# A change to a kernel

A Trainium2 kernel in Tile for eight cores. Each change is traced through the code before it is run; then its result is given, and at the end why.

## The inputs

From the reference program:

~~~python
D_MODEL = 1024
BATCH = 1
SEQ = 2048
DEPTH = 1
N_META = 16
GRID_W = 64
HEAD_DIM = 128
N_Q_HEADS = 4
N_KV_HEADS = 2
Q_GROUP = N_Q_HEADS // N_KV_HEADS
ATTN_W = N_Q_HEADS * HEAD_DIM
KV_W = N_KV_HEADS * HEAD_DIM
N_FOURIER_GROUPS = 4
FOURIER_GROUP_W = 128
FOURIER_W = N_FOURIER_GROUPS * FOURIER_GROUP_W
MIX_W = ATTN_W + FOURIER_W
IN_PROJ_W = ATTN_W + 2 * KV_W + FOURIER_W
D_FF = 4 * D_MODEL
Q_BLOCK = 128
ROPE_THETA = 10000.0
ROPE_AXIS_DIM = HEAD_DIM // 2
RMS_EPS = 1e-6
kernel_name = 'hymba_axial_gqa_fnet_encoder_block'
_drawn_inputs = setup_float32
def setup_float32(seed: int = 0) -> dict:
    key = jax.random.key(0)
    ks = jax.random.split(key, 16)
    f32 = jnp.float32
    def gain(k, shape):
        return 1.0 + 0.02 * jax.random.normal(k, shape, f32)
    x = jax.random.normal(ks[0], (BATCH, SEQ, D_MODEL), f32)
    meta_tokens = jax.random.normal(ks[1], (N_META, D_MODEL), f32)
    g_mix = gain(ks[2], (DEPTH, D_MODEL))
    w_in = jax.random.normal(ks[3], (DEPTH, D_MODEL, IN_PROJ_W), f32) * D_MODEL ** -0.5
    g_q = gain(ks[4], (DEPTH, HEAD_DIM))
    g_k = gain(ks[5], (DEPTH, HEAD_DIM))
    w_fourier = jax.random.normal(ks[6], (DEPTH, N_FOURIER_GROUPS, FOURIER_GROUP_W, FOURIER_GROUP_W), f32) * FOURIER_GROUP_W ** -0.5
    g_attn_out = gain(ks[7], (DEPTH, ATTN_W))
    g_fourier_out = gain(ks[8], (DEPTH, FOURIER_W))
    w_out = jax.random.normal(ks[9], (DEPTH, MIX_W, D_MODEL), f32) * MIX_W ** -0.5
    g_mlp = gain(ks[10], (DEPTH, D_MODEL))
    w_up = jax.random.normal(ks[11], (DEPTH, D_MODEL, D_FF), f32) * D_MODEL ** -0.5
    w_down = jax.random.normal(ks[12], (DEPTH, D_FF, D_MODEL), f32) * D_FF ** -0.5
    g_final = gain(ks[13], (D_MODEL,))
    return {'x': x, 'meta_tokens': meta_tokens, 'g_mix': g_mix, 'w_in': w_in, 'g_q': g_q, 'g_k': g_k,
            'w_fourier': w_fourier, 'g_attn_out': g_attn_out, 'g_fourier_out': g_fourier_out, 'w_out': w_out,
            'g_mlp': g_mlp, 'w_up': w_up, 'w_down': w_down, 'g_final': g_final}
def setup_float32(seed=0):
    import zlib
    import numpy as np
    out = dict(_drawn_inputs(seed))
    spreads = {}
    factors = {'g_q': 5.227,
     'g_k': 4.577,
     'g_attn_out': 5.432,
     'g_fourier_out': 5.578,
     'g_mlp': 3.862,
     'g_final': 2.742}
    for name, (base, spread) in spreads.items():
        noise = np.random.default_rng([zlib.crc32(name.encode()), seed]).standard_normal(out[name].shape)
        drawn = base * np.exp(spread * noise) if base else spread * noise
        out[name] = __import__('jax').numpy.asarray(drawn.astype(out[name].dtype))
    for name, factor in factors.items():
        out[name] = (out[name] * factor).astype(out[name].dtype)
    return out
def setup_inputs():
    return {k: jnp.asarray(v).astype(jnp.bfloat16) for k, v in setup_float32(0).items()}
~~~

## The kernel

This version passes the check below.

~~~python
import math
import numpy as np
import concourse.bass as bass
from concourse import mybir
from concourse.replica_groups import CoreAddress, get_dma_mask_from_physical, logical_to_physical_core_id
BF = mybir.dt.bfloat16
F16 = mybir.dt.float16
F32 = mybir.dt.float32
AF = mybir.ActivationFunctionType
OP = mybir.AluOpType
AX = mybir.AxisListType
L = 2064
NM = 16
TOK = 256
EPS = 1e-6
KB = 1024
def input_shard_spec():
    return {
        "x": (None, ("core_a", "core_b", "hbm"), None),
        "w_fourier": (None, ("core_a", "core_b"), None, None),
    }
def _route(src, dst):
    s_, d_ = logical_to_physical_core_id(src), logical_to_physical_core_id(dst)
    a = CoreAddress.from_physical(d_)
    return (a.rid, a.pnc), get_dma_mask_from_physical(s_, d_)
def _rope_tables():
    inv = 10000.0 ** (-np.arange(0, 64, 2, dtype=np.float64) / 64)
    def tab(row, col):
        ar = inv[:, None] * row[None, :]
        ac = inv[:, None] * col[None, :]
        ang = np.concatenate([ar, ar, ac, ac], 0)
        return np.cos(ang), np.sin(ang)
    mc, ms = tab(np.full((NM,), -1.0), np.arange(NM, dtype=np.float64))
    real = np.zeros((8, 128, 2, TOK), np.float16)
    for c in range(8):
        t = np.arange(TOK) + c * TOK
        cc, ss = tab((t // 64).astype(np.float64), (t % 64).astype(np.float64))
        real[c, :, 0], real[c, :, 1] = cc, ss
    meta = np.stack([mc, ms], 1).astype(np.float16)
    return real, meta
def _dft_tables():
    main = np.zeros((2, 128, 2, 2, 4, 264))
    left = np.zeros((2, 5, 2, 2, 264))
    l = np.arange(517)
    wt = np.ones(517)
    wt[0] = wt[516] = 0.5
    for h in range(2):
        for par in range(2):
            k = 512 * h + 2 * np.arange(264) + par
            ang = 2 * np.pi * ((l[:, None] * k[None, :]) % L) / L
            for a, f in ((0, np.cos), (1, np.sin)):
                m = f(ang) * wt[:, None]
                main[h, :, a, par] = m[:512].reshape(4, 128, 264).transpose(1, 0, 2)
                left[h, :, a, par] = m[512:]
    return main.astype(np.float16).reshape(2, 128, 4224), left.astype(np.float16).reshape(2, 5, 1056)
def _small_consts():
    n = np.arange(128)
    ident = np.eye(128)
    R = np.zeros((128, 128))
    for d in range(128):
        if (d % 64) < 32:
            R[d + 32, d] = -1.0
        else:
            R[d - 32, d] = 1.0
    ang = 2 * np.pi * np.outer(n, n) / 128
    s = 1.0 / math.sqrt(128.0)
    return np.concatenate([ident, R, np.cos(ang) * s, np.sin(ang) * s], 1).astype(np.float16)
def kernel(tc, ins, outs):
    nc = tc.nc
    E = mybir.EngineType
    with tc.manual_schedule(engines={E.PE, E.SP, E.Pool}):
        _body(tc, nc, ins, outs)
def _body(tc, nc, ins, outs):
    real_tab, meta_tab = _rope_tables()
    d_rope = nc.inline_tensor(real_tab.reshape(8, 128, 2 * TOK), name="rope_real")
    cst_np = np.concatenate([_small_consts(), meta_tab.reshape(128, 32)], 1)
    d_cst = nc.inline_tensor(np.ascontiguousarray(cst_np), name="small_cst")
    dft_main, dft_left = _dft_tables()
    d_dft = nc.inline_tensor(dft_main, name="dft_main")
    d_dfl = nc.inline_tensor(dft_left, name="dft_left")
    def after(inst, dep):
        tc.add_manual_dep(
            inst.ins, dep.ins.name,
            mybir.DependencyInfo(mybir.DependencyClass.Sync, mybir.DependencyReason.DATA),
            reason="paced load")
    x_d = ins["x"][0]
    w_in = ins["w_in"][0].rearrange("(k p) c -> p k c", p=128)
    w_up = ins["w_up"][0].rearrange("(k p) f -> p k f", p=128)
    w_dn = ins["w_down"][0].rearrange("(c t p) d -> c p t d", p=128, t=4)
    w_o = ins["w_out"][0].rearrange("(k p) d -> p k d", p=128)
    out_d = outs[0][0].rearrange("(r b p) d -> b p r d", b=2, p=128)
    GR = [list(range(8))]
    SC = 1.0 / math.sqrt(128.0)
    with tc.sbuf_pool(name="main", bufs=1) as pool, \
            tc.psum_pool(name="ps", bufs=1) as psp, \
            nc.allow_low_precision(reason="fp16/bf16 operands with fp32 accumulation"):
        def T(off, shape, dt, name):
            return pool.tile(shape, dt, name=name, tag=name, offset=int(off))
        def P(bank, shape, dt, name, off=0):
            return psp.tile(shape, dt, name=name, tag=name, offset=int(bank * 2048 + off))
        wup = [T(i * 8 * KB, [128, 8, 512], BF, f"wup{i}") for i in range(8)]
        wkv = T(64 * KB, [128, 8, 512], BF, "wkv")
        wu = T(72 * KB, [128, 8, 512], BF, "wu")
        wq = T(80 * KB, [128, 8, 512], BF, "wq")
        dft = T(88 * KB, [128, 2, 2, 4, 264], F16, "dft")
        dfl = T(88 * KB + 8448, [5, 2, 2, 264], F16, "dfl")
        fe = T(99 * KB, [128, 1034], F16, "fe")
        fo = T(99 * KB + 2080, [128, 1034], F16, "fo")
        kva = [T(107 * KB + b * 8256, [128, 8, 516], F16, f"kva{b}") for b in range(2)]
        usend = T(123.5 * KB, [128, 8, 256], F16, "usend")
        um = T(127.5 * KB, [128, 16], F16, "um")
        B2 = 144 * KB
        ulr = T(B2, [128, 2048], F16, "ulr")
        tt = T(B2 + 4160, [128, 2, 2, 4, 128], F16, "tt")
        ttl = T(B2 + 8256, [5, 2, 2, 128], F16, "ttl")
        xT = T(B2 + 9280, [128, 8, 272], F16, "xT")
        B3 = 160 * KB
        xfq = [T(B3 + b * 4128, [128, 4, 257], F32, f"xf{b}") for b in range(2)]
        xb = T(B3 + 8256, [128, 2, 1024], BF, "xb")
        B3b = B3 + 8256 + 4096
        kvm = [T(B3b + b * 1056, [128, 516], F16, f"kvm{b}") for b in range(2)]
        QT = T(B3b + 2112, [128, 4, 256], F16, "QT")
        B4 = B3b + 2112 + 2048
        ysend = T(B4, [128, 8, 256], F16, "ysend")
        yall = T(B4 + 4 * KB, [128, 8, 256], F16, "yall")
        PT = [T(B4 + 8 * KB + i * 2 * KB, [128, 2, 512], BF, f"PT{i}") for i in range(4)]
        aT = T(B4 + 16 * KB, [128, 4, 256], F16, "aT")
        yT = T(B4 + 18 * KB, [128, 4, 256], F16, "yT")
        B5 = B4 + 20 * KB
        cst = T(B5, [128, 544], F16, "cst")
        tabs = T(B5 + 1088, [128, 2, 272], F16, "tabs")
        idb = T(B5 + 2176, [128, 128], BF, "idb")
        onb = T(B5 + 2432, [128, 128], BF, "onb")
        gst = T(B5 + 2688, [16, 128], BF, "gst")
        gT = T(B5 + 2944, [128, 26], F32, "gT")
        wf = T(B5 + 3072, [128, 128], BF, "wf")
        AB = T(B5 + 3328, [128, 2, 128], F16, "AB")
        gfin = T(B5 + 3840, [128, 1024], BF, "gfin")
        kmeta = T(B5 + 5888, [128, 2, 16], F16, "kmeta")
        gsq = T(B5 + 5952, [128, 2], BF, "gsq")
        sm = T(B5 + 5984, [128, 64], F32, "sm")
        vmeta = T(B5 + 6240, [16, 2, 130], F16, "vmeta")
        xm = T(B5 + 6784, [16, 1024], BF, "xm")
        oall = T(B5 + 8832, [128, 4, 2, 128], F16, "oall")
        ob_ = [oall[:, :, b, :] for b in range(2)]
        jk = T(123.5 * KB, [128, 512], BF, "jk")
        gst1 = T(B5 + 11008, [8, 128], BF, "gst1")
        gqk = T(B5 + 11264, [2, 128], BF, "gqk")
        flg = T(B5 + 10880, [128, 16], F32, "flg")
        flgb = T(B5 + 10944, [128, 1], BF, "flgb")
        flgi = T(B5 + 10976, [1, 1], mybir.dt.int32, "flgi")
        B6 = 128 * KB
        junk = T(B6 + 7 * KB + 512, [128, 1024], BF, "junk")
        hn = T(B6 + 2 * KB, [128, 2, 1024], F16, "hn")
        hnm = T(B6 + 6 * KB, [16, 1024], F16, "hnm")
        ident = cst[:, 0:128]
        Rm = cst[:, 128:256]
        Cc = cst[:, 256:384]
        Sc = cst[:, 384:512]
        xv = x_d.rearrange("(b p) d -> p b d", p=128)
        nc.sync.dma_start(out=xb[:, 0], in_=xv[:, 0])
        nc.scalar.dma_start(out=xb[:, 1], in_=xv[:, 1])
        nc.gpsimd.dma_start(out=xm[:], in_=ins["meta_tokens"][:, :])
        nc.sync.dma_start(out=gst1[0:8, :], in_=ins["g_mix"][0].rearrange("(k p) -> k p", p=128))
        nc.sync.dma_start(out=cst[:, 0:128], in_=d_cst[:, 0:128])
        nc.sync.dma_start(out=wkv[:, :, 0:256], in_=w_in[:, :, 512:768])
        nc.gpsimd.dma_start(out=gqk[0:1, :], in_=ins["g_q"][:, :])
        nc.gpsimd.dma_start(out=gqk[1:2, :], in_=ins["g_k"][:, :])
        nc.sync.dma_start(out=wkv[:, :, 256:512], in_=w_in[:, :, 768:1024])
        nc.sync.dma_start(out=cst[:, 128:544], in_=d_cst[:, 128:544])
        pid = nc.sync.partition_id()
        nc.sync.dma_start(out=tabs[:, :, 0:256], in_=d_rope[bass.ds(pid, 1), :, :].rearrange("o p (a t) -> p (o a) t", a=2))
        for q in range(2):
            nc.sync.dma_start(out=wq[:, 4 * q:4 * q + 4, :], in_=w_in[:, 4 * q:4 * q + 4, 0:512])
        nc.gpsimd.dma_start(out=gst[0:4, :], in_=ins["g_attn_out"][0].rearrange("(k p) -> k p", p=128))
        nc.gpsimd.dma_start(out=gst[4:8, :], in_=ins["g_fourier_out"][0].rearrange("(k p) -> k p", p=128))
        nc.gpsimd.dma_start(out=gst[8:16, :], in_=ins["g_mlp"][0].rearrange("(k p) -> k p", p=128))
        for q in range(2):
            nc.sync.dma_start(out=wu[:, 4 * q:4 * q + 4, :], in_=w_in[:, 4 * q:4 * q + 4, 1024:1536])
        nc.sync.dma_start(out=wf[:], in_=ins["w_fourier"][0, 0])
        pid_v = nc.vector.partition_id()
        pid_t = nc.tensor.partition_id()
        nc.vector.memset(sm[:], 0.0)
        epsT = sm[:, 63:64]
        nc.vector.memset(epsT, EPS)
        nc.scalar.activation(sm[:, 62:63], epsT, AF.Abs_reciprocal_sqrt, bias=epsT, scale=1.0)
        warm = T(B6, [128, 512], BF, "warm")
        nc.vector.memset(onb[:], 1.0)
        nc.vector.memset(warm[:], 0.0)
        pw = P(5, [128, 512], F32, "pw")
        for _ in range(7):
            nc.tensor.matmul(pw[:], onb[:], warm[:], start=True, stop=True)
        for b in range(2):
            nc.vector.memset(kvm[b][:, 256:516].rearrange("p (a f) -> p a f", f=130)[:, :, 128:130], 1.0)
        nc.vector.memset(vmeta[:, :, 128:130], 1.0)
        nc.vector.tensor_copy(out=idb[:], in_=ident)
        def rstd(dst, ss, n, p=128):
            nc.scalar.activation(dst, ss, AF.Abs_reciprocal_sqrt, bias=epsT[0:p], scale=1.0 / n)
        for b in range(2):
            nc.scalar.activation(junk[:], xb[:, b, :], AF.Square, accum_out=sm[:, b:b + 1])
            rstd(sm[:, 4 + b:5 + b], sm[:, b:b + 1], 1024)
            nc.vector.tensor_scalar(out=hn[:, b, :], in0=xb[:, b, :], scalar1=sm[:, 4 + b:5 + b], scalar2=None, op0=OP.mult)
        pg = P(7, [128, 8], BF, "pg")
        nc.tensor.transpose(pg[:], gst1[:], idb[0:8, 0:8])
        nc.vector.tensor_copy(out=gT[:, 0:8], in_=pg[:])
        g_mix, g_q, g_k = gT[:, 0:8], gT[:, 8:9], gT[:, 9:10]
        g_at, g_fo, g_ml = gT[:, 10:14], gT[:, 14:18], gT[:, 18:26]
        nc.scalar.activation(junk[0:16], xm[:], AF.Square, accum_out=sm[0:16, 2:3])
        rstd(sm[0:16, 6:7], sm[0:16, 2:3], 1024, 16)
        nc.vector.tensor_scalar(out=hnm[:], in0=xm[:], scalar1=sm[0:16, 6:7], scalar2=None, op0=OP.mult)
        for b in range(2):
            px = P(b, [128, 8, 128], F16, f"px{b}")
            for k in range(8):
                nc.tensor.transpose(px[:, k, :], hn[:, b, k * 128:(k + 1) * 128], ident)
            for q in range(2):
                ks = slice(4 * q, 4 * q + 4)
                nc.vector.tensor_tensor(out=xT[:, ks, b * 128:128 + b * 128], in0=px[:, ks, :],
                                        in1=g_mix[:, ks].unsqueeze(2).to_broadcast([128, 4, 128]), op=OP.mult)
        pxm = P(6, [128, 8, 16], F16, "pxm")
        def meta_transpose():
            for k in range(8):
                nc.tensor.transpose(pxm[:, k, :], hnm[:, k * 128:(k + 1) * 128], ident[0:16, 0:16])
            nc.vector.tensor_tensor(out=xT[:, :, 256:272], in0=pxm[:],
                                    in1=g_mix.unsqueeze(2).to_broadcast([128, 8, 16]), op=OP.mult)
        nshift = sm[:, 10:11]
        def shift_of_gains():
            pgq = P(7, [128, 2], BF, "pgq")
            nc.tensor.transpose(pgq[:], gqk[:], idb[0:2, 0:2])
            nc.vector.tensor_copy(out=gT[:, 8:10], in_=pgq[:])
            nc.vector.tensor_tensor(out=gsq[:], in0=gT[:, 8:10], in1=gT[:, 8:10], op=OP.mult)
        def shift_of_gains2():
            pgs = P(7, [128, 2], F32, "pgs")
            nc.tensor.matmul(pgs[:], onb[:], gsq[:], start=True, stop=True)
            nc.vector.memset(sm[:, 11:12], 0.5)
            nc.vector.tensor_copy(out=sm[:, 8:10], in_=pgs[:])
            nc.vector.tensor_scalar(out=nshift, in0=sm[:, 8:9], scalar1=sm[:, 9:10], scalar2=1.0 / (128.0 * 128.0), op0=OP.mult, op1=OP.mult)
            nc.gpsimd.tensor_tensor(out=nshift, in0=nshift, in1=sm[:, 11:12], op=OP.pow)
            nc.vector.tensor_scalar(out=nshift, in0=nshift, scalar1=-4.0, scalar2=None, op0=OP.mult)
        rhs_ = {}
        def st_(n):
            return 4 * n
        def rope_a(pp, n, g, idx, base):
            qg = T(base, [128, 2, n], F16, f"qg{idx}")
            sq = T(base + st_(n), [128, 2, n], BF, f"sq{idx}")
            nc.scalar.activation(sq[:], pp[:], AF.Square)
            nc.scalar.activation(qg[:], pp[:], AF.Copy, scale=g)
            return qg, sq, base
        def rope_b(st, n, tab, outs_, idx, pr, ps):
            qg, sq, base = st
            rh = T(base + 2 * st_(n), [128, 2, n], F16, f"rh{idx}")
            rhs_[idx] = rh
            t2 = T(base + 3 * st_(n), [128, 2, n], F16, f"t2{idx}")
            for j in range(2):
                nc.tensor.matmul(ps[:, j, :], onb[:], sq[:, j, :], start=True, stop=True)
            for j in range(2):
                nc.tensor.matmul(pr[:, j, :], Rm, qg[:, j, :], start=True, stop=True)
            nc.scalar.activation(rh[:], ps[:], AF.Abs_reciprocal_sqrt, bias=epsT, scale=1.0 / 128)
            cosb = tab[:, 0:1, :].to_broadcast([128, 2, n])
            sinb = tab[:, 1:2, :].to_broadcast([128, 2, n])
            nc.vector.tensor_tensor(out=t2[:], in0=pr[:], in1=sinb, op=OP.mult)
            nc.vector.tensor_tensor(out=qg[:], in0=qg[:], in1=cosb, op=OP.mult)
            nc.vector.tensor_tensor(out=qg[:], in0=qg[:], in1=t2[:], op=OP.add)
            for o_, sl in outs_:
                nc.vector.tensor_tensor(out=o_, in0=qg[:, :, sl], in1=rh[:, :, sl], op=OP.mult)
        ka = {}
        def kproj(b):
            n = 128 + 16 * b
            pk = P(2 + b, [128, 2, n], F32, f"pk{b}")
            for j in range(2):
                for k in range(8):
                    nc.tensor.matmul(pk[:, j, :], wkv[:, k, j * 128:(j + 1) * 128], xT[:, k, b * 128:b * 128 + n],
                                     start=(k == 0), stop=(k == 7))
            ka[b] = rope_a(pk, n, g_k, b, B6 + 10 * KB + b * 2 * KB)
        def vproj(b):
            pv = P(4 + b, [128, 256], F32, f"pv{b}")
            for k in range(8):
                nc.tensor.matmul(pv[:], xT[:, k, b * 128:128 + b * 128], wkv[:, k, 256:512],
                                 start=(k == 0), stop=(k == 7))
            nc.scalar.activation(kvm[b][:, 256:516].rearrange("p (a f) -> p a f", f=130)[:, :, 0:128], pv[:].rearrange("p (j d) -> p j d", j=2), AF.Copy)
        def krope(b):
            kb_ = kvm[b][:, 0:256].rearrange("p (j t) -> p j t", j=2)
            if b == 0:
                kp = P(6, [128, 2, 2, 128], F32, "kp0")
                rope_b(ka[0], 128, tabs[:, :, 0:128], [(kb_, slice(0, 128))], 0, kp[:, 0], kp[:, 1])
            else:
                pr = P(7, [128, 2, 144], F32, "kpr1")
                ps = P(2, [128, 2, 144], F32, "kps1")
                rope_b(ka[1], 144, tabs[:, :, 128:272], [(kb_, slice(0, 128)), (kmeta[:], slice(128, 144))], 1, pr, ps)
        pu = [P(2 + q, [128, 2, 256], F32, f"pu{q}") for q in range(2)]
        us = usend[:].rearrange("p (g h) t -> p g h t", h=2)
        def uproj(g):
            for k in range(8):
                nc.tensor.matmul(pu[g // 2][:, g % 2, :], wu[:, k, g * 128:(g + 1) * 128], xT[:, k, 0:256],
                                 start=(k == 0), stop=(k == 7))
        def u_out(q):
            gs = slice(2 * q, 2 * q + 2)
            nc.vector.tensor_copy(out=us[:, gs, 0, :], in_=pu[q][:])
            nc.vector.tensor_copy(out=us[:, gs, 1, :], in_=us[:, gs, 0, :])
        q_st = {}
        def qproj(q, between=None):
            pq = P(q, [128, 2, 256], F32, f"pq{q}")
            for j in range(2):
                h = 2 * q + j
                if j == 1 and between is not None:
                    between()
                for k in range(8):
                    nc.tensor.matmul(pq[:, j, :], wq[:, k, h * 128:(h + 1) * 128], xT[:, k, 0:256],
                                     start=(k == 0), stop=(k == 7))
            q_st[q] = rope_a(pq, 256, g_q, 2 + q, q * 4 * KB)
        def qrope(q):
            pr = P(4 + 2 * q, [128, 2, 256], F32, f"qpr{q}")
            ps = P(5 + 2 * q, [128, 2, 256], F32, f"qps{q}")
            rope_b(q_st[q], 256, tabs[:, :, 0:256], [(QT[:, 2 * q:2 * q + 2, :], slice(0, 256))], 2 + q, pr, ps)
        shift_of_gains()
        nc.vector.tensor_copy(out=tabs[:, :, 256:272], in_=cst[:, 512:544].rearrange("p (a t) -> p a t", a=2))
        kproj(0)
        meta_transpose()
        vproj(0)
        krope(0)
        kproj(1)
        shift_of_gains2()
        vproj(1)
        qproj(0, lambda: krope(1))
        qproj(1)
        pvm = P(3, [16, 256], F32, "pvm")
        for k in range(8):
            nc.tensor.matmul(pvm[:], xT[:, k, 256:272], wkv[:, k, 256:512], start=(k == 0), stop=(k == 7))
        nc.scalar.activation(vmeta[:, :, 0:128], pvm[:].rearrange("p (j d) -> p j d", j=2), AF.Copy)
        qrope(0)
        uproj(0)
        pg2 = P(7, [128, 16], BF, "pg2")
        nc.tensor.transpose(pg2[:], gst[:], idb[0:16, 0:16])
        nc.vector.tensor_copy(out=gT[:, 10:26], in_=pg2[:])
        uproj(1)
        u_out(0)
        qrope(1)
        pum = P(1, [128, 16], F32, "pum")
        for k in range(8):
            nc.tensor.matmul(pum[:], wu[:, k, bass.ds((pid_t // 2) * 128, 128)], xT[:, k, 256:272], start=(k == 0), stop=(k == 7))
        nc.scalar.activation(um[:], pum[:], AF.Copy)
        nc.scalar.activation(sm[:, 12:13], rhs_[3][:, 0, 0:1], AF.Exp)
        uproj(2)
        pab = P(0, [128, 2, 128], F32, "pab")
        nc.tensor.matmul(pab[:, 0, :], Cc, wf[:], start=True, stop=True)
        nc.tensor.matmul(pab[:, 1, :], Sc, wf[:], start=True, stop=True)
        nc.scalar.activation(AB[:], pab[:, 0:2, :], AF.Copy)
        uproj(3)
        u_out(1)
        with tc.collective(replica_groups=GR, shared_outs=[kva[0][:], kva[1][:], ulr[:]], sems=3) as cc:
            incs = [cc.remote_dma_broadcast_einops(kva[b][:], kvm[b][:], remote_sem=cc.sems[b], repeat="R p f -> S p R f")
                    for b in range(2)]
            incs.append(cc.remote_dma_broadcast_einops(ulr[:].rearrange("p (r t) -> p r t", r=8), usend[:],
                                                       remote_sem=cc.sems[2], rearrange="R p S f -> S p R f"))
            for s_, i_, t_ in zip(cc.sems, incs, (kva[0], kva[1], ulr)):
                cc.wait_inc(s_, i_, acquire=[t_[:]])
        fd = T(80 * KB, [128, 2, 2, 520], F16, "fd")
        def folds():
            for dst, op in ((fe, OP.add), (fo, OP.subtract)):
                nc.vector.tensor_tensor(out=dst[:, 16:1033], in0=ulr[:, 0:1017], in1=ulr[:, 1016:2033][:, ::-1], op=op)
                nc.vector.tensor_tensor(out=dst[:, 1:16], in0=um[:, 1:16], in1=ulr[:, 2033:2048][:, ::-1], op=op)
                nc.vector.tensor_tensor(out=dst[:, 0:1], in0=um[:, 0:1], in1=um[:, 0:1], op=op)
            for a, src in ((0, fe), (1, fo)):
                for par in range(2):
                    op = OP.add if (a + par) % 2 == 0 else OP.subtract
                    nc.vector.tensor_tensor(out=fd[:, a, par, 0:517], in0=src[:, 0:517], in1=src[:, 516:1033][:, ::-1], op=op)
        def f_ttl():
            ptl = P(6, [5, 2, 2, 128], F32, "ptl")
            for a in range(2):
                for par in range(2):
                    nc.tensor.matmul(ptl[:, a, par, :], fd[:, a, par, 512:517], AB[:, a, :], start=True, stop=True)
            nc.vector.tensor_copy(out=ttl[:], in_=ptl[:])
        def f_tt(a, par):
            pt_ = P(7 - par, [128, 4, 128], F32, f"pT{a}{par}")
            for lt in range(4):
                nc.tensor.matmul(pt_[:, lt, :], fd[:, a, par, lt * 128:(lt + 1) * 128], AB[:, a, :], start=True, stop=True)
            nc.vector.tensor_copy(out=tt[:, a, par], in_=pt_[:])
        ls = 1.0 / math.sqrt(float(L))
        P_ = T(72 * KB, [128, 2, 264], F32, "Psb")
        D_ = T(75 * KB, [128, 528], F16, "Dsb")
        M_ = T(77 * KB, [128, 528], F16, "Msb")
        yf = ysend[:].rearrange("p s t -> p (s t)")
        def f_pq(par, a):
            pp = P(6 + a, [128, 264], F32, f"pPQ{a}{par}")
            for lt in range(4):
                nc.tensor.matmul(pp[:], tt[:, a, par, lt, :], dft[:, a, par, lt, :], start=(lt == 0), stop=False)
            nc.tensor.matmul(pp[:], ttl[:, a, par, :], dfl[:, a, par, :], start=False, stop=True)
            if a == 0:
                nc.vector.tensor_scalar(out=P_[:, par, :], in0=pp[:], scalar1=ls, scalar2=None, op0=OP.mult)
            else:
                for dst, sg in ((D_, -ls), (M_, ls)):
                    nc.vector.scalar_tensor_tensor(out=dst[:].rearrange("p (i r) -> p r i", r=2)[:, par, :], in0=pp[:], scalar=sg,
                                                   in1=P_[:, par, :], op0=OP.mult, op1=OP.add)
        def f_send():
            nc.vector.tensor_copy(out=yf[:, 0:512], in_=D_[:, 16:528])
            nc.vector.tensor_copy(out=yf[:, 512:1024], in_=D_[:, 16:528])
            nc.vector.tensor_copy(out=yf[:, 1024:1536], in_=M_[:, 1:513][:, ::-1])
            nc.vector.tensor_copy(out=yf[:, 1536:2048], in_=yf[:, 1024:1536])
            with tc.collective(replica_groups=GR, shared_outs=[yall[:]], sems=1) as cc:
                (recv,) = cc.sems
                inc = cc.remote_dma_broadcast_einops(yall[:], ysend[:], remote_sem=recv, rearrange="R p S f -> S p R f")
                cc.wait_inc(recv, inc, acquire=[yall[:]])
        def k_tile(t, j):
            if t == 16:
                return kmeta[:, j, :]
            return kva[t // 8][:, t % 8, j * 128:(j + 1) * 128]
        def v_tile(t, j, n=129):
            if t == 16:
                return vmeta[:, j, 0:n]
            return kva[t // 8][:, t % 8, 256 + j * 130:256 + j * 130 + n]
        groups = [(2 * i, 2 * i + 1) for i in range(8)] + [(16,)]
        marks = {}
        accs = [None, None]
        def scores(b, gi):
            ps = P(6 if 9 * b + gi == 1 else 0 if 9 * b + gi == 0 else 2 * ((9 * b + gi + 1) % 2), [128, 2, 512], F32, f"s{b}_{gi}")
            pt = PT[(9 * b + gi) % 4]
            m = 16 if groups[gi][0] == 16 else 128
            for i, t in enumerate(groups[gi]):
                for j in range(2):
                    mm = nc.tensor.matmul(ps[0:m, i, j * 256:(j + 1) * 256].rearrange("p (h q) -> p h q", h=2),
                                          k_tile(t, j), QT[:, 2 * j:2 * j + 2, b * 128:(b + 1) * 128],
                                          start=True, stop=True)
            marks[(b, gi)] = mm
            n = len(groups[gi])
            nc.scalar.activation(pt[0:m, 0:n, :], ps[0:m, 0:n, :], AF.Exp, bias=nshift[0:m], scale=SC)
        def pvmm(b, gi):
            if gi == 0:
                accs[b] = P(4, [128, 4, 256], F32, f"acc{b}")
            pt = PT[(9 * b + gi) % 4]
            m = 16 if groups[gi][0] == 16 else 128
            for i, t in enumerate(groups[gi]):
                for h in range(4):
                    nc.tensor.matmul(accs[b][:, h, 0:129], pt[0:m, i, h * 128:(h + 1) * 128], v_tile(t, h // 2),
                                     start=(t == 0 and h % 2 == 0), stop=(t == 16), skip_group_check=True)
        def normalize(b):
            acc = accs[b]
            lsum = sm[:, 16 + 4 * b:20 + 4 * b]
            nc.vector.tensor_copy(out=lsum.unsqueeze(2), in_=acc[:, :, 128:129])
            if b == 1:
                okl = flg[:, 0:8]
                nc.vector.tensor_scalar(out=okl, in0=sm[:, 16:24], scalar1=1e-22, scalar2=None, op0=OP.is_ge)
                nc.vector.tensor_scalar(out=flg[:, 8:16], in0=sm[:, 16:24], scalar1=1e30, scalar2=None, op0=OP.is_le)
                nc.vector.tensor_tensor(out=okl, in0=okl, in1=flg[:, 8:16], op=OP.mult)
                nc.vector.tensor_reduce(out=flgb[:], in_=okl, axis=AX.X, op=OP.min)
            rl = sm[:, 24 + 4 * b:28 + 4 * b]
            nc.vector.reciprocal(out=rl, in_=lsum)
            nc.vector.tensor_tensor(out=ob_[b], in0=acc[:, :, 0:128],
                                    in1=rl.unsqueeze(2).to_broadcast([128, 4, 128]), op=OP.mult)
        def attn_post(b, bank, tag=""):
            nc.scalar.activation(jk[:].rearrange("p (h d) -> p h d", h=4), ob_[b], AF.Square, accum_out=sm[:, 32 + b:33 + b])
            pt_ = P(bank, [128, 4, 128], F16, f"pat{tag}{b}")
            for h in range(4):
                nc.tensor.transpose(pt_[:, h, :], ob_[b][:, h, :], ident)
            nc.vector.tensor_tensor(out=aT[:, :, b * 128:(b + 1) * 128], in0=pt_[:],
                                    in1=g_at.unsqueeze(2).to_broadcast([128, 4, 128]), op=OP.mult)
        wo = T(128 * KB, [128, 8, 1024], BF, "wo")
        pieces = []
        def bulk(dst, src):
            ld = nc.sync.dma_start(out=dst, in_=src)
            after(ld, pieces[-3] if len(pieces) >= 3 else marks[(0, 2)])
            pieces.append(ld)
        fill = {(0, 5): [f_ttl], (0, 6): [lambda: f_tt(0, 0)], (0, 7): [lambda: f_tt(0, 1)], (0, 8): [lambda: f_tt(1, 0)]}
        scores(0, 0)
        folds()
        scores(0, 1)
        for gi in range(2, 9):
            pvmm(0, gi - 2)
            scores(0, gi)
            for f in fill.get((0, gi), []):
                f()
        dft_src = d_dft[bass.ds(pid % 2, 1), :, :].rearrange("o p (a r t k) -> p (o a) r t k", a=2, r=2, t=4)
        for a in range(2):
            bulk(dft[:, a], dft_src[:, a])
        bulk(dfl[:], d_dfl[bass.ds(pid % 2, 1), :, :].rearrange("o p (a r k) -> p (o a) r k", a=2, r=2))
        for q in (2, 3, 0, 1):
            bulk(wo[:, 2 * q:2 * q + 2, :], w_o[:, 2 * q:2 * q + 2, :])
        for i in range(8):
            for q in range(2):
                bulk(wup[i][:, 4 * q:4 * q + 4, :], w_up[:, 4 * q:4 * q + 4, i * 512:(i + 1) * 512])
        nc.sync.dma_start(out=gfin[:], in_=ins["g_final"][:].unsqueeze(0).to_broadcast([128, 1024]))
        pvmm(0, 7)
        f_tt(1, 1)
        scores(1, 0)
        f_pq(0, 0)
        pvmm(0, 8)
        normalize(0)
        f_pq(0, 1)
        scores(1, 1)
        f_pq(1, 0)
        pvmm(1, 0)
        f_pq(1, 1)
        f_send()
        scores(1, 2)
        pvmm(1, 1)
        scores(1, 3)
        pvmm(1, 2)
        scores(1, 4)
        pvmm(1, 3)
        attn_post(0, 6)
        scores(1, 5)
        pvmm(1, 4)
        scores(1, 6)
        pvmm(1, 5)
        scores(1, 7)
        hsel = (pid_v + 2) // 4 % 2
        ysel = T(B4, [128, 4, 256], F16, "ysel")
        ysq = T(B4 + 2 * KB, [128, 4, 256], BF, "ysq")
        nc.vector.tensor_copy(out=ysel[:].unsqueeze(2),
                              in_=yall[:].rearrange("p (g h) t -> p g h t", h=2)[:, :, bass.ds(hsel, 1), :])
        nc.vector.tensor_tensor(out=ysq[:], in0=ysel[:], in1=ysel[:], op=OP.mult)
        nc.vector.tensor_tensor(out=yT[:], in0=ysel[:], in1=g_fo.unsqueeze(2).to_broadcast([128, 4, 256]), op=OP.mult)
        def half_proj(dst, src, k0, b, hf):
            for k in range(4):
                nc.tensor.matmul(dst, src[:, k, b * 128:(b + 1) * 128], wo[:, k0 + k, hf * 512:(hf + 1) * 512],
                                 start=(k == 0), stop=(k == 3))
        pfs = {}
        def fpart(b, hf):
            if hf == 0:
                pfs[b] = P(2 - 2 * b, [128, 2, 512], F32, f"pf{b}")
            half_proj(pfs[b][:, hf, :], yT, 4, b, hf)
        def fadd(b):
            if True:
                nc.vector.scalar_tensor_tensor(out=xfq[b][:, :, 0:256], in0=pfs[b][:].rearrange("p a (i c) -> p (a i) c", i=2), scalar=rf[:, b:b + 1],
                                               in1=xb[:, b, :].rearrange("p (q c) -> p q c", q=4), op0=OP.mult, op1=OP.add)
        pvmm(1, 6)
        scores(1, 8)
        pssf = P(7, [128, 2, 1], F32, "pssf")
        for b in range(2):
            for g in range(4):
                nc.tensor.matmul(pssf[:, b, :], ysq[:, g, b * 128:(b + 1) * 128], onb[:, 0:1], start=(g == 0), stop=(g == 3))
        rf = sm[:, 36:38]
        nc.vector.memset(sm[:, 60:62], -0.5)
        nc.vector.tensor_scalar(out=rf, in0=pssf[:].rearrange("p b o -> p (b o)"), scalar1=1.0 / 512, scalar2=EPS, op0=OP.mult, op1=OP.add)
        nc.gpsimd.tensor_tensor(out=rf, in0=rf, in1=sm[:, 60:62], op=OP.pow)
        pvmm(1, 7)
        fpart(0, 0)
        pvmm(1, 8)
        normalize(1)
        fpart(0, 1)
        fadd(0)
        fpart(1, 0)
        pfl = P(7, [1, 1], F32, "pfl")
        nc.tensor.matmul(pfl[:], flgb[:], onb[:, 0:1], start=True, stop=True)
        nc.vector.tensor_copy(out=flgi[:], in_=pfl[:])
        attn_post(1, 6)
        fpart(1, 1)
        flag = nc.values_load(flgi[0:1, 0:1], min_val=0, max_val=128)
        def redo_with_max():
            pf_ = T(80 * KB, [128, 2064], BF, "fb_p")
            ptf = T(84.5 * KB, [128, 17, 128], BF, "fb_pt")
            qv = QT[:].rearrange("p h t -> p (h t)")
            ov = oall[:].rearrange("p h b d -> p (h b d)")
            with tc.For_i(0, 8) as i:
                j = i // 4
                sA = P(4, [128, 2048], F32, "fb_s")
                sav = P(2, [128, 160], F32, "fb_m")
                sB, av = sav[:, 0:16], sav[:, 16:145]
                q_ = qv[:, bass.ds(i * 128, 128)]
                for t in range(16):
                    nc.tensor.matmul(sA[:, t * 128:(t + 1) * 128], q_, kva[t // 8][:, t % 8, bass.ds(j * 128, 128)],
                                     start=True, stop=True)
                nc.tensor.matmul(sB, q_, kmeta[:].rearrange("p j t -> p (j t)")[:, bass.ds(j * 16, 16)], start=True, stop=True)
                nc.vector.tensor_reduce(out=sm[:, 50:51], in_=sA[:], axis=AX.X, op=OP.max)
                nc.vector.tensor_reduce(out=sm[:, 51:52], in_=sB, axis=AX.X, op=OP.max)
                nc.vector.tensor_tensor(out=sm[:, 52:53], in0=sm[:, 50:51], in1=sm[:, 51:52], op=OP.max)
                nc.vector.tensor_scalar(out=sm[:, 53:54], in0=sm[:, 52:53], scalar1=-SC, scalar2=None, op0=OP.mult)
                nc.scalar.activation(pf_[:, 0:2048], sA[:], AF.Exp, bias=sm[:, 53:54], scale=SC)
                nc.scalar.activation(pf_[:, 2048:2064], sB, AF.Exp, bias=sm[:, 53:54], scale=SC)
                for c in range(3):
                    n = 8 if c < 2 else 1
                    m = 128 if c < 2 else 16
                    pt_ = P(3, [128, 8, 128], BF, f"fb_t{c}")
                    for u in range(n):
                        t = 8 * c + u
                        nc.tensor.transpose(pt_[0:m, u, :], pf_[:, t * 128:t * 128 + m], idb[:])
                    nc.vector.tensor_copy(out=ptf[0:m, 8 * c:8 * c + n, :], in_=pt_[0:m, 0:n, :])
                for t in range(17):
                    if t == 16:
                        v_ = vmeta[:].rearrange("p j f -> p (j f)")[:, bass.ds(j * 130, 129)]
                    else:
                        v_ = kva[t // 8][:, t % 8, bass.ds(j * 130 + 256, 129)]
                    nc.tensor.matmul(av, ptf[0:(16 if t == 16 else 128), t, :], v_, start=(t == 0), stop=(t == 16))
                nc.vector.reciprocal(out=sm[:, 54:55], in_=av[:, 128:129])
                nc.vector.tensor_scalar(out=ov[:, bass.ds(i * 128, 128)], in0=av[:, 0:128], scalar1=sm[:, 54:55], scalar2=None, op0=OP.mult)
            for b in range(2):
                attn_post(b, 3, "fb")
        with tc.If(flag < 128):
            redo_with_max()
        fadd(1)
        mT = T(B3b, [128, 8, 256], BF, "mT")
        hb = [T(B4 + 8 * KB + 2 * KB * b, [128, 1024], BF, f"hb{b}") for b in range(2)]
        jk3 = T(B4 + 12 * KB, [128, 1024], BF, "jk3")
        ra = sm[:, 38:40]
        rstd(ra, sm[:, 32:34], 512)
        def apart(b, hf):
            pa = P((6 + hf) if b == 0 else (4 + hf), [128, 512], F32, f"pa{b}{hf}")
            half_proj(pa[:], aT, 0, b, hf)
            xh = xfq[b][:, 2 * hf:2 * hf + 2, 0:256]
            nc.vector.scalar_tensor_tensor(out=xh, in0=pa[:].rearrange("p (i c) -> p i c", i=2), scalar=ra[:, b:b + 1],
                                           in1=xh, op0=OP.mult, op1=OP.add)
            nc.scalar.activation(hb[b][:, hf * 512:(hf + 1) * 512].rearrange("p (i c) -> p i c", i=2), xh, AF.Copy)
        def mtrans(b, hf):
            pm = P(2 - 2 * b + hf, [128, 4, 128], BF, f"pm{b}{hf}")
            for k in range(4):
                kk = hf * 4 + k
                nc.tensor.transpose(pm[:, k, :], hb[b][:, kk * 128:(kk + 1) * 128], idb[:])
            nc.vector.tensor_tensor(out=mT[:, hf * 4:hf * 4 + 4, b * 128:(b + 1) * 128], in0=pm[:],
                                    in1=g_ml[:, hf * 4:hf * 4 + 4].unsqueeze(2).to_broadcast([128, 4, 128]), op=OP.mult)
        hT = T(B2, [128, 32, 256], BF, "hT")
        ups = {}
        UB = [6, 4, 0, 2]
        def up(f4, bs):
            if f4 not in ups:
                ups[f4] = P(UB[f4 % 4], [128, 4, 256], F32, f"up{f4}")
            pu_ = ups[f4]
            c = slice(bs[0] * 128, (bs[-1] + 1) * 128)
            for i in range(4):
                for k in range(8):
                    nc.tensor.matmul(pu_[:, i, c], wup[f4][:, k, i * 128:(i + 1) * 128], mT[:, k, c],
                                     start=(k == 0), stop=(k == 7), skip_group_check=True)
        def act2(f4):
            rr = T(B4 + (f4 % 2) * 2 * KB, [128, 4, 256], BF, f"rr{f4}")
            nc.scalar.activation(rr[:], ups[f4][:], AF.Relu)
            nc.vector.tensor_tensor(out=hT[:, 4 * f4:4 * f4 + 4, :], in0=rr[:], in1=rr[:], op=OP.mult)
        apart(0, 0)
        apart(0, 1)
        apart(1, 0)
        mtrans(0, 0)
        mtrans(0, 1)
        apart(1, 1)
        def r2_of(b):
            ss = sm[:, 40 + b:41 + b]
            nc.scalar.activation(jk3[:].rearrange("p (q c) -> p q c", q=4), xfq[b][:, :, 0:256], AF.Square, accum_out=ss)
            nc.vector.tensor_scalar(out=ss, in0=ss, scalar1=1.0 / 1024, scalar2=EPS, op0=OP.mult, op1=OP.add)
            nc.vector.reciprocal(out=sm[:, 42 + b:43 + b], in_=ss)
            nc.vector.tensor_copy(out=xfq[b][:, :, 256:257], in_=sm[:, 42 + b:43 + b].unsqueeze(1).to_broadcast([128, 4, 1]))
        up(0, [0])
        mtrans(1, 0)
        mtrans(1, 1)
        up(1, [0])
        up(0, [1])
        act2(0)
        up(1, [1])
        act2(1)
        for b in range(2):
            r2_of(b)
        wdn = [T(64 * KB + i * 8 * KB, [128, 4, 1024], BF, f"wdn{i}") for i in range(8)]
        for i in range(8):
            for q in range(2):
                bulk(wdn[i][:, 2 * q:2 * q + 2, :], w_dn[i][:, 2 * q:2 * q + 2, :])
        CH = [(0, 1), (128, 2), (192, 4), (224, 4)]
        g_f = ins["g_final"]
        gfs, xs, msum, gall = {1: gfin}, [], {}, []
        mm_off = {2: 6 * KB, 4: 6 * KB + 512}
        for c in (2, 4):
            m_ = T(B4 + mm_off[c], [128, c, 128 // c], F32, f"msum{c}")
            if c == 2:
                a0, a1 = ident[:, 0:64], ident[:, 64:128]
            else:
                a0, a1 = msum[2][:, 0, 0:32], msum[2][:, 0, 32:64]
            n = 128 // c
            nc.vector.tensor_tensor(out=m_[:], in0=a0.unsqueeze(1).to_broadcast([128, c, n]),
                                    in1=a1.unsqueeze(1).to_broadcast([128, c, n]), op=OP.add)
            msum[c] = m_
            gfs[c] = T(B4 + (4 if c == 2 else 5) * KB, [128, 1024 // c], BF, f"gfs{c}")
            for q in range(c):
                w = 1024 // c
                nc.sync.dma_start(out=gfs[c][q * n:(q + 1) * n, :], in_=g_f[q * w:(q + 1) * w].unsqueeze(0).to_broadcast([n, w]))
        xs_off = [None, B3 + 8256, B3 + 8256 + 2080, B4 + 14 * KB]
        gall_off = [0, 16 * KB, 24 * KB, 28 * KB]
        for i, (t0, c) in enumerate(CH):
            n = 128 // c
            gall.append(T(gall_off[i], [128, 8, 1024 // c], BF, f"gall{i}"))
            if c == 1:
                xs.append(xfq[0])
                continue
            x_ = T(xs_off[i], [128, 4 // c, 257], F32, f"xs{i}")
            for q in range(c):
                nc.sync.dma_start(out=x_[q * n:(q + 1) * n], in_=xfq[1][t0 - 128:t0 - 128 + n, q * 4 // c:(q + 1) * 4 // c, :])
            xs.append(x_)
        for f4 in range(2, 8):
            up(f4, [0, 1])
            act2(f4)
        def down(i, hook=None):
            t0, c = CH[i]
            n, w, u = 128 // c, 1024 // c, 4 // c
            acc = sm[:, 44 + 4 * i:48 + 4 * i]
            x_ = xs[i]
            pieces_ = [(0, 2), (2, 4)] if c == 1 else [(0, u)]
            for j, (u0, u1) in enumerate(pieces_):
                po = P([6, 4, 0, 2][i] + j, [128, 256 * (u1 - u0)], F32, f"po{i}{j}")
                for f in range(32):
                    if f == 12 and j == 0 and hook is not None:
                        hook()
                    for q in range(c):
                        nc.tensor.matmul(po[q * n:(q + 1) * n, :], hT[:, f, t0:t0 + n],
                                         wdn[f // 4][:, f % 4, q * w + u0 * 256:q * w + u1 * 256],
                                         start=(f == 0), stop=(f == 31), skip_group_check=True)
                xv_ = x_[:, u0:u1, 0:256]
                nc.vector.scalar_tensor_tensor(out=xv_, in0=po[:].rearrange("p (u d) -> p u d", d=256), scalar=x_[:, 0, 256:257],
                                               in1=xv_, op0=OP.mult, op1=OP.add)
                nc.scalar.activation(jk3[:, 0:256 * (u1 - u0)].rearrange("p (u d) -> p u d", d=256), xv_, AF.Square,
                                     accum_out=acc[:, j:j + 1])
        OB_OFF = [0, 2 * KB, 3 * KB, 3 * KB + 512]
        def final(i):
            t0, c = CH[i]
            u = 4 // c
            acc = sm[:, 44 + 4 * i:48 + 4 * i]
            x_ = xs[i]
            ro = acc[:, 2:3]
            if c == 1:
                nc.vector.tensor_tensor(out=ro, in0=acc[:, 0:1], in1=acc[:, 1:2], op=OP.add)
                rstd(ro, ro, 1024)
            else:
                pss = P([6, 4, 0, 2][i] + 1, [128, 1], F32, f"pss{i}")
                nc.tensor.matmul(pss[:], msum[c][:].rearrange("p c n -> p (c n)"), acc[:, 0:1], start=True, stop=True)
                rstd(ro, pss[:], 1024)
            o_ = T(B4 + 8 * KB + OB_OFF[i], [128, u, 256], BF, f"ob{i}")[:]
            nc.vector.scalar_tensor_tensor(out=o_, in0=x_[:, :, 0:256], scalar=ro,
                                           in1=gfs[c][:].rearrange("p (u d) -> p u d", d=256), op0=OP.mult, op1=OP.mult)
            return o_.rearrange("p u d -> p (u d)")
        ov_ = outs[0][0].rearrange("(r n) d -> n r d", r=8)
        def store(i, own=None):
            t0, c = CH[i]
            n, w = 128 // c, 1024 // c
            dst = outs[0][0].rearrange("(r n) (q w) -> q n r w", r=8, q=c)[:, t0:t0 + n]
            if own is not None:
                last_own[0] = nc.sync.dma_start(out=dst[:, :, 0, :], in_=own)
            else:
                for q in range(c):
                    on_act = q % 2 and i == 3
                    d_ = (nc.scalar if on_act else nc.sync).dma_start(out=dst[q, :, 1:8, :], in_=gall[i][q * n:(q + 1) * n, 1:8])
                    if on_act:
                        tc.add_manual_dep(d_.ins, last_own[0].ins.name,
                                          mybir.DependencyInfo(mybir.DependencyClass.NoSync, mybir.DependencyReason.DATA),
                                          reason="store order")
        last_own = [None]
        obs = {}
        down(0)
        for i in range(1, 4):
            down(i, lambda: obs.update({i - 1: final(i - 1)}))
        obs[3] = final(3)
        with tc.collective(replica_groups=GR, shared_outs=[g_[:] for g_ in gall], sems=4) as cc:
            for arm in tc.SwitchCoreId([mybir.EngineType.Pool, mybir.EngineType.SP, mybir.EngineType.Activation], n=128):
                r = arm.logical % 8
                if r == 0:
                    cc.wait_entry_barrier(synchronizes=[g_[:] for g_ in gall])
                    total = sum(_route(arm.logical + q, arm.logical)[1].bit_count() for q in range(1, 8))
                    for i in range(4):
                        store(i, obs[i])
                        cc.wait_inc(cc.sems[i], total, acquire=[gall[i][:]])
                        store(i)
                else:
                    (rid, pnc), mask = _route(arm.logical, arm.logical - r)
                    for i in range(4):
                        cc.remote_dma(gall[i][:, r, :], obs[i], remote_sem=cc.sems[i], pid=pnc, routing_id=rid, dma_engine_mask=mask)
~~~

## The check

Each version is built for the chip and then run in the instruction-level simulator with its race detector on. The run must end, and the outputs must be finite and agree with the reference within bounds. A version can fail by a data race, a semaphore race, a deadlock, NaN or inf, wrong values, a read of memory that it has not written, or a refusal by the build. The simulator fills memory that was never written with NaN and refuses most reads of bytes that still belong to an earlier tile. Tile gives a tile its slot at its first write; tiles of one tag take their slots in the order in which the code first writes them, while other ready work may be reordered; a deadlock over slots is found when the kernel is built.

## Change 1, to the kernel above

~~~diff
--- before.py
+++ after.py
@@ -288,8 +288,8 @@
                 rope_b(ka[1], 144, tabs[:, :, 128:272], [(kb_, slice(0, 128)), (kmeta[:], slice(128, 144))], 1, pr, ps)
         pu = [P(2 + q, [128, 2, 256], F32, f"pu{q}") for q in range(2)]
         us = usend[:].rearrange("p (g h) t -> p g h t", h=2)
-        def uproj(g):
-            for k in range(8):
+        def uproj(g, ks=range(8)):
+            for k in ks:
                 nc.tensor.matmul(pu[g // 2][:, g % 2, :], wu[:, k, g * 128:(g + 1) * 128], xT[:, k, 0:256],
                                  start=(k == 0), stop=(k == 7))
         def u_out(q):
@@ -332,27 +332,13 @@
         nc.tensor.transpose(pg2[:], gst[:], idb[0:16, 0:16])
         nc.vector.tensor_copy(out=gT[:, 10:26], in_=pg2[:])
         uproj(1)
+        qrope(1)
         u_out(0)
-        qrope(1)
         pum = P(1, [128, 16], F32, "pum")
         for k in range(8):
             nc.tensor.matmul(pum[:], wu[:, k, bass.ds((pid_t // 2) * 128, 128)], xT[:, k, 256:272], start=(k == 0), stop=(k == 7))
         nc.scalar.activation(um[:], pum[:], AF.Copy)
         nc.scalar.activation(sm[:, 12:13], rhs_[3][:, 0, 0:1], AF.Exp)
-        uproj(2)
-        pab = P(0, [128, 2, 128], F32, "pab")
-        nc.tensor.matmul(pab[:, 0, :], Cc, wf[:], start=True, stop=True)
-        nc.tensor.matmul(pab[:, 1, :], Sc, wf[:], start=True, stop=True)
-        nc.scalar.activation(AB[:], pab[:, 0:2, :], AF.Copy)
-        uproj(3)
-        u_out(1)
-        with tc.collective(replica_groups=GR, shared_outs=[kva[0][:], kva[1][:], ulr[:]], sems=3) as cc:
-            incs = [cc.remote_dma_broadcast_einops(kva[b][:], kvm[b][:], remote_sem=cc.sems[b], repeat="R p f -> S p R f")
-                    for b in range(2)]
-            incs.append(cc.remote_dma_broadcast_einops(ulr[:].rearrange("p (r t) -> p r t", r=8), usend[:],
-                                                       remote_sem=cc.sems[2], rearrange="R p S f -> S p R f"))
-            for s_, i_, t_ in zip(cc.sems, incs, (kva[0], kva[1], ulr)):
-                cc.wait_inc(s_, i_, acquire=[t_[:]])
         fd = T(80 * KB, [128, 2, 2, 520], F16, "fd")
         def folds():
             for dst, op in ((fe, OP.add), (fo, OP.subtract)):
@@ -459,9 +445,24 @@
             after(ld, pieces[-3] if len(pieces) >= 3 else marks[(0, 2)])
             pieces.append(ld)
         fill = {(0, 5): [f_ttl], (0, 6): [lambda: f_tt(0, 0)], (0, 7): [lambda: f_tt(0, 1)], (0, 8): [lambda: f_tt(1, 0)]}
+        uproj(2)
+        pab = P(0, [128, 2, 128], F32, "pab")
+        nc.tensor.matmul(pab[:, 0, :], Cc, wf[:], start=True, stop=True)
+        nc.tensor.matmul(pab[:, 1, :], Sc, wf[:], start=True, stop=True)
+        nc.scalar.activation(AB[:], pab[:, 0:2, :], AF.Copy)
+        uproj(3, range(4))
         scores(0, 0)
+        uproj(3, range(4, 8))
+        u_out(1)
+        scores(0, 1)
+        with tc.collective(replica_groups=GR, shared_outs=[kva[0][:], kva[1][:], ulr[:]], sems=3) as cc:
+            incs = [cc.remote_dma_broadcast_einops(kva[b][:], kvm[b][:], remote_sem=cc.sems[b], repeat="R p f -> S p R f")
+                    for b in range(2)]
+            incs.append(cc.remote_dma_broadcast_einops(ulr[:].rearrange("p (r t) -> p r t", r=8), usend[:],
+                                                       remote_sem=cc.sems[2], rearrange="R p S f -> S p R f"))
+            for s_, i_, t_ in zip(cc.sems, incs, (kva[0], kva[1], ulr)):
+                cc.wait_inc(s_, i_, acquire=[t_[:]])
         folds()
-        scores(0, 1)
         for gi in range(2, 9):
             pvmm(0, gi - 2)
             scores(0, gi)
~~~

### Trace

1. The diff, hunk by hunk.
 - `uproj(g, ks=range(8))`: contraction steps become selectable; the flags still key on `k == 0` and `k == 7`. It touches `pu[g // 2]`, banks 2 and 3.
 - `qrope(1)` moves ahead of `u_out(0)`: banks 6 and 7 against `pu0` in bank 2 and `usend`.
 - `uproj(2)`, `pab`, `AB`, `uproj(3)`, `u_out(1)` and the three-semaphore collective on `kva[0]`, `kva[1]`, `ulr` leave their old place, before `folds` is defined.
 - They reappear after `fill`. New order: `uproj(2)`, `pab`, `AB`, `uproj(3, range(4))`, `scores(0, 0)`, `uproj(3, range(4, 8))`, `u_out(1)`, `scores(0, 1)`, collective, `folds()`, then the loop from `gi = 2`.

2. Split `uproj(3)`. The first call runs k = 0..3, with `start` true only at k = 0. The second runs k = 4..7, with `stop` at k = 7. Together these are the same eight products into `pu[1][:, 1, :]`, bank 3. Could the matmuls in between clear the partial sum's bits? The Trainium skill (PSUM) states that a starting matmul clears the whole 2 KiB bank on the quadrants it writes, and only that bank. `scores(0, 0)` has 9*0+0 = 0, hence `P(0, ...)`, 4096 bytes, banks 0 and 1. Bank 3 is untouched, so the sum survives. `uproj(2)` had its k = 7 before `uproj(3)` cleared bits there, so nothing more accumulates on it.

3. Banks of the moved scores. Banks 0 and 1 held `pab` and `pum`. Both are written, and their readers, `AF.Copy` into `AB` and `um`, are listed before `scores(0, 0)`, so the tracked dependency orders the new writes after those reads. `scores(0, 1)` has 9*0+1 = 1, hence `P(6, ...)`, banks 6 and 7. `qrope(1)` used 4+2 = 6 and 5+2 = 7, and its readers also come earlier in the code.

4. `qrope(1)` before `u_out(0)`: `u_out(0)` reads `pu0` in bank 2, which `uproj(0)` and `uproj(1)` completed. `qrope(1)` writes only banks 6 and 7, its scratch near 4 KB and `QT`. No byte is shared, so the swap only changes Vector order.

5. Operands of `scores(0, 0)`: `k_tile(t, j), QT[:, 2 * j:2 * j + 2, ...]`. `QT` comes from `qrope(0)` and `qrope(1)`, and `nshift` from `shift_of_gains2()`, all earlier. `k_tile(0, 0)` is `kva[0][:, 0, 0:128]` and `k_tile(1, 1)` is `kva[0][:, 1, 128:256]`. Who writes `kva[0]` before this?
 A search by name finds `kproj` and `krope` writing `kvm[b]` and `kmeta`, not `kva`. The only writer is `cc.remote_dma_broadcast_einops(kva[b][:], kvm[b][:], ...)`, made visible by `cc.wait_inc(s_, i_, acquire=[t_[:]])`. Both now stand after `scores(0, 1)`.

6. Can scheduling still put the arrival first? `tc.manual_schedule(engines={E.PE, E.SP, E.Pool})` keeps PE in written order, and the dependencies follow the accesses as written: a read with no earlier write has no producer to wait for. The later acquire of `kva[0]` instead becomes a write after those reads. No semaphore wait on `cc.sems[0]` lies ahead of the matmuls. `scores(0, 1)` repeats this with t = 2 and 3, `kva[0][:, 2, ...]` and `kva[0][:, 3, ...]`.

7. What do those bytes hold? `kva0` spans 107 KB to 107 KB + 8256. `fo` ends at 99 KB + 2080 + 2068, about 103.1 KB; `usend` begins at 123.5 KB; `wq`, `dft` and `dfl` lie below 99 KB. `wdn5` at 104 to 112 KB does overlap, but it is written much later. So the range has never been written, and under Tile `kva0` has not yet had the first write that gives it its slot.

8. Could remote writes race with these reads as well? A peer core may be sending `kva` while this one reads. Whether the collective's entry holds the peers until the reads are released is not in the printed lines. Either way the read lacks data on every schedule, so this question comes second.

9. Remaining places. `fd` at 80 KB covers `wq`, whose last reader `qproj(1)` is earlier. `folds()` follows the acquire of `ulr`, and `usend` is complete after `u_out(1)`, before the send. `pvmm(0, 0)` reads values from `kva` after the acquire. The score groups from `gi = 2` also follow it.

10. Weighing. The split accumulation and the bank reuse hold. The certain fault is the read of `kva[0]` by the first two score groups before its only writer. It is expected to be met as a read of memory never written; NaN through `AF.Exp` would be its consequence, and a race with arriving data is only possible. The forecast is failure by an unwritten read.

Verdict before the run: it reads memory that it has not written, or goes out of bounds (chance of passing: 3 in 100).

### Result

The version read memory that it had not written, or went out of bounds.

~~~text
concourse.bass_interp.WorkerFailure: Worker process crashed during simulation: 1 (exit code 1), 2 (exit code 1), 3 (exit code 1), 4 (exit code 1), 5 (exit code 1), 6 (exit code 1), 7 (exit code 1), 8 (exit code 1)
Worker 1 raised RuntimeError: Attempt to read data for sbuf tensor kva0_117 (id: 21) accessed memory that's uninitialized
(The other workers' errors are in this exception's `raised`, and on stderr.)
~~~

## Trying a fix

Step 5 found this: worker 1's uninitialized `kva0_117` is `kva[0]`, read by `scores(0, 0)` and `scores(0, 1)`. Its arrival must precede both, but `usend` is incomplete until `u_out(1)`. Splitting the exchange supplies both orders and keeps the interleaving; moving the whole collective up would not.

~~~diff
--- before.py
+++ after.py
@@ -446,4 +446,9 @@
             pieces.append(ld)
         fill = {(0, 5): [f_ttl], (0, 6): [lambda: f_tt(0, 0)], (0, 7): [lambda: f_tt(0, 1)], (0, 8): [lambda: f_tt(1, 0)]}
+        with tc.collective(replica_groups=GR, shared_outs=[kva[0][:], kva[1][:]], sems=2) as cc:
+            incs = [cc.remote_dma_broadcast_einops(kva[b][:], kvm[b][:], remote_sem=cc.sems[b], repeat="R p f -> S p R f")
+                    for b in range(2)]
+            for s_, i_, t_ in zip(cc.sems, incs, kva):
+                cc.wait_inc(s_, i_, acquire=[t_[:]])
         uproj(2)
         pab = P(0, [128, 2, 128], F32, "pab")
@@ -456,11 +461,9 @@
         u_out(1)
         scores(0, 1)
-        with tc.collective(replica_groups=GR, shared_outs=[kva[0][:], kva[1][:], ulr[:]], sems=3) as cc:
-            incs = [cc.remote_dma_broadcast_einops(kva[b][:], kvm[b][:], remote_sem=cc.sems[b], repeat="R p f -> S p R f")
-                    for b in range(2)]
-            incs.append(cc.remote_dma_broadcast_einops(ulr[:].rearrange("p (r t) -> p r t", r=8), usend[:],
-                                                       remote_sem=cc.sems[2], rearrange="R p S f -> S p R f"))
-            for s_, i_, t_ in zip(cc.sems, incs, (kva[0], kva[1], ulr)):
-                cc.wait_inc(s_, i_, acquire=[t_[:]])
+        with tc.collective(replica_groups=GR, shared_outs=[ulr[:]], sems=1) as cc:
+            (recv,) = cc.sems
+            inc = cc.remote_dma_broadcast_einops(ulr[:].rearrange("p (r t) -> p r t", r=8), usend[:],
+                                                 remote_sem=recv, rearrange="R p S f -> S p R f")
+            cc.wait_inc(recv, inc, acquire=[ulr[:]])
         folds()
         for gi in range(2, 9):
~~~

Both score groups now follow the acquires of `kva[0]` and `kva[1]`, whose sends need only `kvm`, so no core waits on its own later work. `ulr` is still acquired before `folds()`. The three counts stay the same but are spread over two collectives. The new risk is the extra collective: a reused semaphore slot could let a `ulr` increment race with the `kva` counts. The existing separate `yall` collective makes that less likely. Chance of passing: 80 in 100.

The patched version passed the check.

The pass confirms that the unwritten read is gone, and no race between the two collectives was reported, which the forecast had feared. The patch cures the fault and keeps the interleaving, though it was not run on a chip. It gives up the single collective: in PE order the second half of `uproj(3)`, and with it the `ulr` send, now stands behind the arrival of `kva[0]`. Neither hunk was run alone.

## Why change 1 failed

By a settled rule of the tools, reads of a buffer that stand before its `cc.wait_inc(..., acquire=[...])` do not wait for the count. Before the change, all score groups followed it.

A chip would likely be harmed too (not run). Stale keys would give wrong exponentials for four key tiles. `redo_with_max` recomputes only if a sum leaves the range from 1e-22 to 1e30, which finite stale keys need not cause.

The trace in hindsight. The forecast before the run of the change was right. Step 5 decided it, and step 6 rightly found no wait ahead of the matmuls.

One detail of step 5 is wrong, without effect on its conclusion. `kproj` writes only its PSUM tile and scratch, not `kvm[b]` or `kmeta`; `krope` writes the keys of `kvm[b]` and `kmeta`, and `vproj` and a `memset` write the rest of `kvm[b]`. The bank numbers of steps 2 and 3 hold, and so does the address range of step 7.

Step 8 rested on collective entry behaviour that is not printed. The failing run ended at the uninitialized read and showed no race. In the patched version every read of `kva` follows its acquire, so the question does not arise there. Its pass also agrees with steps 2 to 4 on the split `uproj(3)` and the reordered `qrope(1)`.

To carry over. When a collective is moved past compute, list for each received buffer the first reader under that buffer's own name, and check that it still comes after the matching `cc.wait_inc(..., acquire=...)`; a filled send buffer such as `kvm` proves nothing about `kva`.
